# Two-layer transformer step: differential attention, gated mixing, cross-attention, convolutional feed-forward

A Trainium2 kernel in Tile, and a series of changes to it. Each change is traced through the code, then its result is given.

The kernel keeps the activations `x` feature-major in SBUF, as 8 blocks of 128 features by `T` = 546 columns: 512 prompt columns, a zeroed gap of 2 and 32 sample columns. Weights arrive as a fixed list of `units`; `emit_unit` loads one by DMA into a `raw` tile and splits it into high and low float32r parts in an `hl` tile, and `pop` hands units out in list order while prefetching up to 4. Most matrix products run on TensorE as three hi/lo terms into PSUM banks, and ScalarE, VectorE and GpSimd do the normalisations, softmax, gating and copies. Each layer runs four attention heads into the `og` tiles, two gated pairs into four more tiles, the `w_out` projection, cross-attention and the feed-forward block. The framework generates the semaphores from recorded reads and writes, and tiles of one tag share that tag's slots.

## The inputs

The reference program's inputs, by name, type and shape:

~~~text
x_prompt: float32 [1, 512, 1024]
x_sample: float32 [1, 32, 1024]
cache_da_k: float32 [2, 1, 256, 4, 2, 64]
cache_da_v: float32 [2, 1, 256, 4, 128]
cache_mem_k: float32 [2, 1, 256, 4, 256]
cache_mem_v: float32 [2, 1, 256, 4, 256]
state_ffn_conv: float32 [2, 1, 2, 2816]
mem_prompt: float32 [1, 256, 1024]
norm_mix_g: float32 [2, 1024]
w_in: float32 [2, 1024, 2560]
da_q_norm_g: float32 [2, 64]
da_k_norm_g: float32 [2, 64]
lambda_q1: float32 [2, 64]
lambda_k1: float32 [2, 64]
lambda_q2: float32 [2, 64]
lambda_k2: float32 [2, 64]
da_subln_g: float32 [2, 128]
gm_norm_g: float32 [2, 128]
gm_w_s: float32 [2, 4, 128, 128]
gm_b: float32 [2, 4, 128]
w_out: float32 [2, 1024, 1024]
norm_x_g: float32 [2, 1024]
norm_mem_g: float32 [2, 1024]
wq_c: float32 [2, 1024, 1024]
wk_c: float32 [2, 1024, 1024]
wv_c: float32 [2, 1024, 1024]
wo_c: float32 [2, 1024, 1024]
xq_norm_g: float32 [2, 256]
xk_norm_g: float32 [2, 256]
norm_ffn_g: float32 [2, 1024]
w_up: float32 [2, 1024, 5632]
conv_w: float32 [2, 3, 2816]
conv_b: float32 [2, 2816]
w_down: float32 [2, 2816, 1024]
~~~

## The kernel

This version passes the check below. Parts that the changes do not touch are left out, as marked.

~~~python
import math
from contextlib import ExitStack
import concourse.bass as bass
import concourse.tile as tile
from concourse import mybir
from concourse.masks import make_identity
from concourse._compat import with_exitstack
F32 = mybir.dt.float32
F32R = mybir.dt.float32r
I32 = mybir.dt.int32
AF = mybir.ActivationFunctionType
ALU = mybir.AluOpType
AX = mybir.AxisListType.X
DEPTH = 2
D = 1024
SP = 512
SS = 32
NH = 4
FF = 2816
NF = FF // 128
HF = NF // 2
EPS = 1e-6
T = 546
S0 = 514
NSPL = ((0, 256), (256, 290))
GC = 0.7978845608028654
NEG = -3.0e38
@with_exitstack
def encoder_step(ctx: ExitStack, tc: tile.TileContext, a, o):
    nc = tc.nc
    vec, act, pool, pe, sp = nc.vector, nc.scalar, nc.gpsimd, nc.tensor, nc.sync
    cp = ctx.enter_context(tc.tile_pool(name="const", bufs=1))
    wp = ctx.enter_context(tc.tile_pool(name="wts", bufs=1))
    gp = ctx.enter_context(tc.tile_pool(name="gen", bufs=1))
    tp = ctx.enter_context(tc.tile_pool(name="tmp", bufs=1))
    pp = ctx.enter_context(tc.tile_pool(name="ps", bufs=1, space=bass.MemoryType.PSUM))
    def psR(name):
        return pp.tile([128, 512], F32, tag="R", bufs=4, name=name)
    def psS(name):
        return pp.tile([128, 512], F32, tag="S", bufs=2, name=name)
    def psB(name):
        return pp.tile([128, 512], F32, tag="B", bufs=2, name=name)
    GB = {"og": 4, "kq": 4, "v": 3, "zr": 2, "e": 2, "p": 2, "t4": 2}
    def G(tag, shape, name, dt=F32):
        return gp.tile(shape, dt, tag=tag, bufs=GB[tag], name=name)
    def tmp(shape, name, tag="t", bufs=5, dt=F32):
        return tp.tile(shape, dt, tag=tag, bufs=bufs, name=name)
    ONCE = ("vx", "ve", "rx", "dgs", "ssm", "vm", "ss0", "sss", "ls")
    def tiny(shape, name, dt=F32):
        return tp.tile(shape, dt, tag="y_" + name, bufs=1 if name in ONCE else 2, name=name)
    f32 = lambda ap: ap.bitcast(F32)
    ident = cp.tile([128, 128], F32, name="ident")
    make_identity(nc, ident)
    ones = cp.tile([128, 128], F32, name="ones")
    vec.memset(ones, 1.0)
    rope = cp.tile([128, 2, 5, 16], F32, name="rope")
    sp.dma_start(out=rope, in_=a["rope"])
    x = cp.tile([128, 8, T], F32, name="x")
    hx = cp.tile([128, 8, 2, T], F32R, name="hx")
    xsm = cp.tile([128, 8, 64], F32R, name="xsm")
    units = []
    def build_units():
        for l in range(DEPTH):
            wi = a["w_in"][l]
            def ks(src, k0, n):
                return src[k0 * 128:(k0 + n) * 128].rearrange("(k p) c -> p k c", p=128)
            def two(tag, mat, cols):
                for k0 in (0, 4):
                    units.append((tag, [ks(mat[:, c:c + n], k0, 4) for c, n in cols], 4, sum(n for _, n in cols)))
            kq = lambda h: two(f"kq{h}", wi, [(512 + 128 * h, 128), (128 * h, 128)])
            v_ = lambda j: two(f"v{j}", wi, [(1024 + 256 * j, 256)])
            u_ = lambda j: two(f"u{j}", wi, [(1536 + 256 * j, 256)])
            gv = lambda j: two(f"gv{j}", wi, [(2048 + 256 * j, 256)])
            for f, i in ((kq, 0), (v_, 0), (kq, 1), (kq, 2), (v_, 1), (kq, 3), (gv, 0), (u_, 0), (gv, 1), (u_, 1)):
                f(i)
            for j in range(4):
                src = a["w_out"][l][:, 256 * j:256 * j + 256].rearrange("(b q k p) c -> q b p k c", b=2, q=2, p=128)
                for q in range(2):
                    units.append((f"wout{j}", [src[q, 0], src[q, 1]], 4, 256))
            for h in range(4):
                for nm in ("wq", "wk") if h == 0 else ("wk", "wq"):
                    two(f"{nm}{h}", a[nm + "_c"][l], [(256 * h, 256)])
                two(f"wv{h}", a["wv_c"][l], [(256 * h, 256)])
            for j in range(4):
                two(f"wo{j}", a["wo_c"][l], [(256 * j, 256)])
            for hf in range(2):
                for f in range(hf * HF, hf * HF + HF, 2):
                    w = 128 * min(2, hf * HF + HF - f)
                    for nm, c0 in (("g", 0), ("up", FF)):
                        two(f"{nm}{f}", a["w_up"][l], [(c0 + 128 * f, w)])
                for ct in range(8):
                    for k0, n in ((0, 8), (8, HF - 8)):
                        units.append((f"dn{hf}_{ct}", [ks(a["w_down"][l][:, 128 * ct:128 * ct + 128],
                                                          hf * HF + k0, n)], n, 128))
    gcol = {}
    wt = {}
    state = {"emitted": 0, "popped": 0}
    def emit_unit(i):
        tag, srcs, n, wc = units[i]
        raw = wp.tile([128, 1024], F32, tag="raw", bufs=3, name="raw")
        rv = raw[:, 0:n * wc].rearrange("p (k c) -> p k c", k=n)
        k0 = c0 = 0
        for v in srcs:
            kn, cn = v.shape[1], v.shape[2]
            sp.dma_start(out=rv[:, k0:k0 + kn, c0:c0 + cn], in_=v)
            k0, c0 = (k0, c0 + cn) if kn == n else (k0 + kn, c0)
        hl = wp.tile([128, 2, 1024], F32R, tag="hl", bufs=4, name="hl")
        act.copy(hl[:, 0, 0:n * wc], raw[:, 0:n * wc])
        vec.tensor_tensor(out=hl[:, 1, 0:n * wc], in0=raw[:, 0:n * wc], in1=f32(hl[:, 0, 0:n * wc]), op=ALU.subtract)
        hl = hl[:, :, 0:n * wc].rearrange("p j (k c) -> p j k c", k=n)
        wt[i] = hl
    def prefetch(upto):
        while state["emitted"] < min(upto, len(units)):
            emit_unit(state["emitted"])
            state["emitted"] += 1
    def pop(tag, n=2):
        i = state["popped"]
        prefetch(i + 4)
        res = []
        for j in range(i, i + n):
            assert units[j][0] == tag, (units[j][0], tag)
            res.append(wt.pop(j))
        state["popped"] = i + n
        return res
    def rsq(v, p, n, name):
        y, h, t = (tp.tile([128, n], F32, tag=f"{name}_{v}", bufs=2 if v == "y" else 1, name=name + v)
                   for v in "yht")
        yy, hh, tt = y[0:p, 0:n], h[0:p, 0:n], t[0:p, 0:n]
        vec.tensor_scalar(out=yy.bitcast(I32), in0=v.bitcast(I32), scalar1=-0.5, scalar2=1597463007.0,
                          op0=ALU.mult, op1=ALU.add)
        vec.tensor_scalar(out=hh, in0=v, scalar1=-0.5, scalar2=None, op0=ALU.mult)
        for _ in range(3):
            vec.tensor_tensor(out=tt, in0=yy, in1=yy, op=ALU.mult)
            vec.tensor_tensor(out=tt, in0=tt, in1=hh, op=ALU.mult)
            vec.scalar_tensor_tensor(out=yy, in0=tt, scalar=1.5, in1=yy, op0=ALU.add, op1=ALU.mult)
        return y
    def split(hi, lo, src):
        act.copy(hi, src)
        vec.tensor_tensor(out=lo, in0=src, in1=f32(hi), op=ALU.subtract)
    def gelu2(z, t):
        act.activation(out=t, in_=z, func=AF.Square, scale=math.sqrt(0.044715))
        vec.scalar_tensor_tensor(out=t, in0=t, scalar=1.0, in1=z, op0=ALU.add, op1=ALU.mult)
        act.activation(out=t, in_=t, func=AF.Tanh, scale=GC)
        vec.scalar_tensor_tensor(out=z, in0=t, scalar=1.0, in1=z, op0=ALU.add, op1=ALU.mult)
    ssq_t = {}
    def set_h(kt, g):
        xv = x[:, kt]
        act.activation(out=hx[:, kt, 0], in_=xv, func=AF.Copy, scale=g[:, kt:kt + 1])
        vec.scalar_tensor_tensor(out=hx[:, kt, 1], in0=xv, scalar=g[:, kt:kt + 1], in1=f32(hx[:, kt, 0]),
                                 op0=ALU.mult, op1=ALU.subtract)
        sq = tmp([128, T], "sqx")
        act.activation(out=sq, in_=xv, func=AF.Square)
        if kt == 0:
            ssq_t["x"] = G("t4", [128, T], "ssq")
            pool.tensor_copy(ssq_t["x"], sq)
        else:
            pool.tensor_tensor(out=ssq_t["x"], in0=ssq_t["x"], in1=sq, op=ALU.add)
    def update_x(kt, ps):
        for v, n0, nn in halves(ps):
            vec.tensor_tensor(out=x[:, kt, n0:n0 + nn], in0=v, in1=x[:, kt, n0:n0 + nn], op=ALU.add)
    def halves(ps):
        return [(ps[i][:, 0:nn], n0, nn) for i, (n0, nn) in enumerate(NSPL)]
    def psR2(name, n=0):
        f = psS if n % 3 == 2 else psR
        return [f(name + "a"), f(name + "b")]
    def x_stats(need_bc):
        ss = ssq_t["x"]
        ps = psB("pstat")
        for t in range(4):
            pe.matmul(out=ps[:, 2 * t:2 * t + 2], lhsT=ss[:, 128 * t:128 * t + 128], rhs=ones[:, 0:2],
                      start=True, stop=True)
        pe.matmul(out=ps[0:SS, 8:10], lhsT=ss[:, S0:T], rhs=ones[:, 0:2], start=True, stop=True)
        vx = tiny([128, 5], "vx")
        pool.memset(vx, 1.0)
# ... lines 175 to 187 left out
        for t in range(4):
            vec.tensor_scalar(out=dg[:, t], in0=ident, scalar1=r[:, t:t + 1], scalar2=None, op0=ALU.mult)
        vec.tensor_scalar(out=dgs, in0=ident[0:32, 0:32], scalar1=r[0:32, 4:5], scalar2=None, op0=ALU.mult)
        rbc = cp.tile([128, T], F32, tag="rbc", name="rbc")
        pool.memset(rbc[:, SP:S0], 0.0)
        for i in range(2):
            pb = psS("pbc")
# ... lines 195 to 200 left out
        return r, ve, rbc
    def proj_fm(ps, col, parts):
        for hl, ks, first, last in parts:
            for j, (kk, rh, rl) in enumerate(ks):
                for wpart, mv, st in ((0, rh, True), (0, rl, False), (1, rh, False)):
                    for n0, nn in NSPL:
                        pe.matmul(out=ps[0 if n0 == 0 else 1][:, 0:nn],
                                  lhsT=hl[:, wpart, kk, col * 128:col * 128 + 128],
                                  rhs=mv[:, n0:n0 + nn],
                                  start=first and j == 0 and st,
                                  stop=last and j == len(ks) - 1 and wpart == 1)
    def x_parts(w2):
        return [(w2[i], [(j, hx[:, 4 * i + j, 0], hx[:, 4 * i + j, 1]) for j in range(4)], i == 0, i == 1)
                for i in range(2)]
    def o_parts(w2, ob):
        return [(w2[i], [(j, ob[4 * i + j][:, 0], ob[4 * i + j][:, 1]) for j in range(4)], i == 0, i == 1)
                for i in range(2)]
    def tm_group(out, lh, ll, w2, k8=8):
        for k in range(k8):
            hl = w2[k // 4]
            pe.matmul(out=out, lhsT=lh(k), rhs=hl[:, 0, k % 4], start=(k == 0), stop=False)
            pe.matmul(out=out, lhsT=lh(k), rhs=hl[:, 1, k % 4], start=False, stop=False)
            pe.matmul(out=out, lhsT=ll(k), rhs=hl[:, 0, k % 4], start=False, stop=(k == k8 - 1))
    def proj_tm(w2):
        pr, pv = [], []
        for t in range(4):
# ... lines 227 to 239 left out
    def sum_s(ps, name):
        zt = tmp([32, 256], "zt", tag="zs1", bufs=1)
        zs = tmp([32, 256], name, tag="vs" if name == "vs" else "zs", bufs=2)
        act.copy(zt, ps[32:64, 0:256])
        vec.tensor_tensor(out=zs, in0=ps[0:32, 0:256], in1=zt, op=ALU.add)
        return zs
    LC = {}
    def load_consts(l):
        lam_init = 0.8 - 0.6 * math.exp(-0.3 * l)
        c = {}
        rows = tmp([128, 128], "rows")
        r0 = 0
        def rowload(src, n):
            nonlocal r0
            sp.dma_start(out=rows[r0:r0 + n], in_=src)
            r0 += n
            return r0 - n
        kp = lambda v: v.rearrange("(k p) -> k p", p=128)
        im = rowload(kp(a["norm_mix_g"][l]), 8)
        ix = rowload(kp(a["norm_x_g"][l]), 8)
        imem = rowload(kp(a["norm_mem_g"][l]), 8)
        iff = rowload(kp(a["norm_ffn_g"][l]), 8)
        isub = rowload(kp(a["da_subln_g"][l]), 1)
        ixq = rowload(kp(a["xq_norm_g"][l]), 2)
        icw = rowload(a["conv_w"][l].rearrange("j (f p) -> (j f) p", p=128), 3 * NF)
        icb = rowload(kp(a["conv_b"][l]), NF)
        igm = rowload(kp(a["gm_norm_g"][l]), 1)
        ps = psB("prow")
        pe.transpose(ps[:, 0:r0], rows[0:r0], ident[0:r0, 0:r0])
        cols = cp.tile([128, 128], F32, name=f"cols{l}")
        vec.tensor_copy(cols[:, 0:r0], ps[:, 0:r0])
        srow = tmp([2 * NF, 128], "srow")
        sp.dma_start(out=srow, in_=a["state_ffn_conv"][l, 0].rearrange("j (f p) -> (j f) p", p=128))
        ps = psB("prow")
        pe.transpose(ps[:, 0:2 * NF], srow, ident[0:2 * NF, 0:2 * NF])
        c["st"] = cp.tile([128, 2, NF], F32, name=f"st{l}")
        vec.tensor_copy(c["st"].rearrange("p j f -> p (j f)"), ps[:, 0:2 * NF])
        gcol.setdefault((l, "mix"), cols[:, im:im + 8])
        gcol[(l, "x")] = cols[:, ix:ix + 8]
        gcol[(l, "mem")] = cols[:, imem:imem + 8]
        gcol[(l, "ffn")] = cols[:, iff:iff + 8]
        c["sub"] = cp.tile([128, 1], F32, name=f"sub{l}")
        vec.tensor_scalar(out=c["sub"], in0=cols[:, isub:isub + 1], scalar1=1.0 - lam_init, scalar2=None,
                          op0=ALU.mult)
        c["gmc"] = cols[:, igm:igm + 1]
        c["xq"] = cols[:, ixq:ixq + 2]
        c["cw"] = cols[:, icw:icw + 3 * NF].rearrange("p (j f) -> p j f", f=NF)
        c["cb"] = cols[:, icb:icb + NF]
        lv = tmp([128, 4, 64], "lv")
        for i, n in enumerate(("lambda_q1", "lambda_k1", "lambda_q2", "lambda_k2")):
            sp.dma_start(out=lv[:, i], in_=a[n][l].partition_broadcast(128))
        lp = tmp([128, 2, 64], "lp")
        vec.tensor_tensor(out=lp, in0=lv[:, 0:4:2], in1=lv[:, 1:4:2], op=ALU.mult)
        ls = tiny([128, 2], "ls")
        vec.tensor_reduce(out=ls, in_=lp, axis=AX, op=ALU.add)
        act.activation(out=ls, in_=ls, func=AF.Exp)
        c["nlam"] = cp.tile([128, 1], F32, name=f"nlam{l}")
        vec.tensor_tensor(out=c["nlam"], in0=ls[:, 1:2], in1=ls[:, 0:1], op=ALU.subtract)
        vec.tensor_scalar(out=c["nlam"], in0=c["nlam"], scalar1=-lam_init, scalar2=None, op0=ALU.add)
        LC[l] = c
    def load_consts2(l):
        c = LC[l]
        c["gkq"] = cp.tile([128, 2, 64], F32, tag="gkq", name="gkq")
        for i, n in enumerate(("da_k_norm_g", "da_q_norm_g")):
            sp.dma_start(out=c["gkq"][:, i], in_=a[n][l].partition_broadcast(128))
        c["gmg"] = cp.tile([128, 128], F32, tag="gmg", name="gmg")
        sp.dma_start(out=c["gmg"], in_=a["gm_norm_g"][l].partition_broadcast(128))
        c["gmb"] = cp.tile([128, 4, 128], F32, tag="gmb", name="gmb")
        sp.dma_start(out=c["gmb"].rearrange("p g t -> p (g t)"),
                     in_=a["gm_b"][l].rearrange("g t -> (g t)").partition_broadcast(128))
    def norm_rope(z, p, nt, ss, rs, c, t0):
        z16 = z.rearrange("p t (m d) -> p (t m) d", d=64)
        vec.tensor_tensor(out=z16, in0=z16, in1=rs.unsqueeze(2).to_broadcast([p, 4 * nt, 64]), op=ALU.mult)
# ... lines 313 to 327 left out
    def do_kq(l, h, ve):
        c = LC[l]
        pr, pv, prs = proj_tm(pop(f"kq{h}"))
        z = G("zr", [128, 4, 256], "z")
        sq = G("t4", [128, 4, 256], "sq")
        for i in range(2):
            act.copy(z[:, 2 * i:2 * i + 2], pv[i])
            act.activation(out=sq[:, 2 * i:2 * i + 2], in_=pv[i], func=AF.Square)
        zs = sum_s(prs, "zs")
        sqs = tmp([32, 256], "sqs", tag="zs1", bufs=1)
        act.activation(out=sqs, in_=zs, func=AF.Square)
        ss = tiny([128, 20], "ss")
        pool.memset(ss[:, 16:20], 1.0)
        vec.tensor_reduce(out=ss[:, 0:16], in_=sq.rearrange("p t (m d) -> p (t m) d", d=64), axis=AX, op=ALU.add)
        vec.tensor_reduce(out=ss[0:32, 16:20], in_=sqs.rearrange("p (m d) -> p m d", d=64), axis=AX, op=ALU.add)
        s5 = ss.rearrange("p (t m) -> p t m", m=4)
        vec.scalar_tensor_tensor(out=s5, in0=s5, scalar=1.0 / 64, in1=ve.unsqueeze(2).to_broadcast([128, 5, 4]),
                                 op0=ALU.mult, op1=ALU.add)
        rs = rsq(ss, 128, 20, "rk")
        norm_rope(z, 128, 4, None, rs[:, 0:16], c, 0)
        norm_rope(zs.unsqueeze(1), 32, 1, None, rs[0:32, 16:20], c, 4)
        sp.dma_start(out=o["dkp"][l, 0, :, h].rearrange("(t p) m d -> p t (m d)", p=128), in_=z[:, :, 0:128])
        sp.dma_start(out=o["dks"][l, 0, :, h].rearrange("p m d -> p (m d)"), in_=zs[:, 0:128])
        return z, zs
    def kq_T(l, h, z, zs):
        kT = G("kq", [128, 2, 512], "kT", F32R)
        qT = G("kq", [128, 2, 512], "qT", F32R)
        for half, dst in ((0, kT), (1, qT)):
            ps = psR("ptr")
            for t in range(4):
                pe.transpose(ps[:, 128 * t:128 * t + 128], z[:, t, 128 * half:128 * half + 128], ident)
            if half == 0:
                split(dst[:, 0], dst[:, 1], ps)
            else:
                act.activation(out=dst[:, 0], in_=ps, func=AF.Copy, scale=0.125)
                vec.scalar_tensor_tensor(out=dst[:, 1], in0=ps, scalar=0.125, in1=f32(dst[:, 0]),
                                         op0=ALU.mult, op1=ALU.subtract)
        ck = tmp([128, 2, 128], "ck", tag="ck", bufs=1)
        sp.dma_start(out=ck, in_=a["cache_da_k"][l, 0, :, h].rearrange("(t p) m d -> p t (m d)", p=128))
        ps = psR("ptrs")
        for t in range(2):
            pe.transpose(ps[:, 128 * t:128 * t + 128], ck[:, t], ident)
        for half in range(2):
            pe.transpose(ps[:, 256 + 32 * half:288 + 32 * half], zs[:, 128 * half:128 * half + 128],
                         ident[0:32, 0:32])
        skq = tmp([128, 320], "skq", tag="skq", bufs=2)
        act.copy(skq[:, 0:288], ps[:, 0:288])
        act.activation(out=skq[:, 288:320], in_=ps[:, 288:320], func=AF.Copy, scale=0.125)
        return kT, qT, skq
    def do_v(l, hp, r):
        pr, _, prs = proj_tm(pop(f"v{hp}"))
        vr = G("v", [128, 4, 256], "vr")
        for t in range(4):
            act.activation(out=vr[:, t], in_=pr[t], func=AF.Copy, scale=r[:, t:t + 1])
        zs = sum_s(prs, "vs")
        vec.tensor_scalar(out=zs, in0=zs, scalar1=r[0:32, 4:5], scalar2=None, op0=ALU.mult)
        hv = 2 * hp
        sp.dma_start(out=o["dvp"][l, 0, :, hv:hv + 2].rearrange("(t p) h d -> p t (h d)", p=128), in_=vr)
        sp.dma_start(out=o["dvs"][l, 0, :, hv:hv + 2].rearrange("p h d -> p (h d)"), in_=zs)
        return [(vr[:, :, 128 * j:128 * j + 128], zs[:, 128 * j:128 * j + 128]) for j in range(2)]
    def softmax_diff(ps, p, n, e, c, name, npad=None):
# ... lines 389 to 391 left out
        for m in range(2):
            vec.tensor_reduce(out=mx[0:p, m:m + 1], in_=ps[m][0:p, 0:n], axis=AX, op=ALU.max, negate=True)
            act.activation(out=e[0:p, m, 0:n], in_=ps[m][0:p, 0:n], func=AF.Exp, bias=mx[0:p, m:m + 1],
                           accum_out=sm[0:p, m:m + 1])
        vec.reciprocal(out=ri[0:p, 0:1], in_=sm[0:p, 1:2])
# ... lines 397 to 400 left out
        return sm
    def take_o(po, p, ot, ss):
        junk = tmp([128, 128], "junk", tag="oh", bufs=1)
        act.copy(ot, po)
        act.activation(out=junk[0:p], in_=po, func=AF.Square, accum_out=ss)
    def subnorm(ot, sso, s0, p, n, name):
        s2 = tiny([128, 4], "s2" + name)
        vec.scalar_tensor_tensor(out=s2[0:p, 0:n], in0=s0, scalar=EPS, in1=s0, op0=ALU.mult, op1=ALU.mult)
        vec.scalar_tensor_tensor(out=s2[0:p, 0:n], in0=sso, scalar=1.0 / 128, in1=s2[0:p, 0:n],
                                 op0=ALU.mult, op1=ALU.add)
        r = rsq(s2[0:p, 0:n], p, n, "ro" + name)
        for i in range(n):
            act.activation(out=ot[:, i], in_=ot[:, i], func=AF.Copy, scale=r[0:p, i:i + 1])
    def do_attn(l, h, kqs, vv, og, st):
        c = LC[l]
        kT, qT, skq = kqs
        vh, vs = vv
        s0 = tiny([128, 4], "s0")
        sso = tiny([128, 4], "sso")
        ot = tmp([128, 4, 128], "ot", tag="ot", bufs=1)
        for i in range(4):
# ... lines 422 to 424 left out
            for m in range(2):
                ps.append(psS("pS"))
                pr = slice(64 * m, 64 * m + 64)
                q0 = 128 * i
                for j, (qa, kb) in enumerate(((0, 0), (0, 1), (1, 0))):
# ... lines 430 to 433 left out
            sm = softmax_diff(ps, 128, n, e, c, "")
            pool.tensor_copy(s0[:, i:i + 1], sm[:, 0:1])
            pt = psB("paT")
            for b in range(i + 1):
                pe.transpose(pt[:, 128 * b:128 * b + 128], e[:, 0, 128 * b:128 * b + 128], ident)
            aT = G("p", [128, 512], "aT")
            act.copy(aT[:, 0:n], pt[:, 0:n])
# ... lines 441 to 444 left out
            take_o(po[:, 0:128], 128, ot[:, i], sso[:, i:i + 1])
        subnorm(ot, sso, s0, 128, 4, "")
        pt = psB("poT")
        for i in range(4):
            pe.transpose(pt[:, 128 * i:128 * i + 128], ot[:, i], ident)
        g = og[h]
        act.activation(out=g[:, 0, 0:SP], in_=pt, func=AF.Copy, scale=c["sub"])
        vec.scalar_tensor_tensor(out=g[:, 1, 0:SP], in0=pt, scalar=c["sub"], in1=f32(g[:, 0, 0:SP]),
                                 op0=ALU.mult, op1=ALU.subtract)
        cv = tmp([128, 2, 128], "cv", tag="cv", bufs=1)
        sp.dma_start(out=cv, in_=a["cache_da_v"][l, 0, :, h].rearrange("(t p) d -> p t d", p=128))
        ps = []
        for m in range(2):
            ps.append(psS("pSs"))
            pr = slice(64 * m, 64 * m + 64)
            pe.matmul(out=ps[m][0:32, 0:288], lhsT=skq[pr, 288:320], rhs=skq[pr, 0:288],
                      start=True, stop=True)
        e = G("e", [32, 2, 288], "es")
        sm = softmax_diff(ps, 32, 288, e, c, "s")
        pool.tensor_copy(st["s0"][:, h:h + 1], sm[0:32, 0:1])
        pt = psB("paTs")
        for b in range(2):
            pe.transpose(pt[:, 32 * b:32 * b + 32], e[:, 0, 128 * b:128 * b + 128], ident[0:32, 0:32])
        pe.transpose(pt[0:32, 64:96], e[:, 0, 256:288], ident[0:32, 0:32])
        aT = tmp([128, 96], "aTs", tag="aTs", bufs=1)
        vec.tensor_copy(aT[:, 0:64], pt[:, 0:64])
        vec.tensor_copy(aT[0:32, 64:96], pt[0:32, 64:96])
        po = psB("pos")
        for b in range(2):
            pe.matmul(out=po[0:32, 0:128], lhsT=aT[:, 32 * b:32 * b + 32], rhs=cv[:, b], start=(b == 0), stop=False)
        pe.matmul(out=po[0:32, 0:128], lhsT=aT[0:32, 64:96], rhs=vs, start=False, stop=True)
        take_o(po[0:32, 0:128], 32, st["o"][:, h], st["ss"][:, h:h + 1])
    def do_attn_sample_end(l, hp, og, st):
        c = LC[l]
        hs = slice(2 * hp, 2 * hp + 2)
        subnorm(st["o"][:, hs], st["ss"][:, hs], st["s0"][:, hs], 32, 2, "s")
        pt = psB("posT")
        for h in range(2):
            pe.transpose(pt[:, 32 * h:32 * h + 32], st["o"][:, 2 * hp + h], ident[0:32, 0:32])
        for h in range(2):
            p1 = pt[:, 32 * h:32 * h + 32]
            g = og[2 * hp + h]
            act.activation(out=g[:, 0, S0:T], in_=p1, func=AF.Copy, scale=c["sub"])
            vec.scalar_tensor_tensor(out=g[:, 1, S0:T], in0=p1, scalar=c["sub"], in1=f32(g[:, 0, S0:T]),
                                     op0=ALU.mult, op1=ALU.subtract)
    def load_ws(l):
        w = tmp([128, 4, 128], "ws")
        sp.dma_start(out=w, in_=a["gm_w_s"][l].rearrange("g t s -> t g s"))
        pool.affine_select(out=w, in_=w, compare_op=ALU.is_ge, fill=0.0, base=0,
                           pattern=[[0, 4], [-1, 128]], channel_multiplier=1)
        ps = psB("pws")
        for g in range(4):
            pe.transpose(ps[:, 128 * g:128 * g + 128], w[:, g], ident)
        ws = tmp([128, 4, 128], "wsT", tag="c2", bufs=3)
        act.copy(ws, ps.rearrange("p (g t) -> p g t", g=4))
        return ws
    def do_gv(l, j, r):
        c = LC[l]
        pr, _, prs = proj_tm(pop(f"gv{j}"))
        z = G("zr", [128, 4, 256], "gz")
        t1 = G("t4", [128, 4, 256], "gt")
        for t in range(4):
            act.activation(out=z[:, t], in_=pr[t], func=AF.Copy,
                           scale=r[:, t:t + 1])
        zs = sum_s(prs, "gzs")
        vec.tensor_scalar(out=zs, in0=zs, scalar1=r[0:32, 4:5], scalar2=None, op0=ALU.mult)
        t1s = tmp([32, 256], "gts", tag="zs1", bufs=1)
        ss = tiny([128, 10], "gss")
        pool.memset(ss[:, 8:10], 1.0)
        gelu2(z, t1)
        gelu2(zs, t1s)
        z8 = z.rearrange("p t (g c) -> p (t g) c", c=128)
        zs2 = zs.rearrange("p (g c) -> p g c", c=128)
        for b in range(8):
            act.activation(out=t1[:, b // 2, 128 * (b % 2):128 * (b % 2) + 128], in_=z8[:, b], func=AF.Square,
                           accum_out=ss[:, b:b + 1])
        for b in range(2):
            act.activation(out=t1s[:, 128 * b:128 * b + 128], in_=zs2[:, b], func=AF.Square,
                           accum_out=ss[0:32, 8 + b:9 + b])
        vec.tensor_scalar(out=ss, in0=ss, scalar1=1.0 / 128, scalar2=4 * EPS, op0=ALU.mult, op1=ALU.add)
        rs = rsq(ss, 128, 10, "rg")
        for b in range(8):
            act.activation(out=z8[:, b], in_=z8[:, b], func=AF.Copy, scale=rs[:, b:b + 1])
        vec.tensor_tensor(out=zs2, in0=zs2, in1=rs[0:32, 8:10].unsqueeze(2).to_broadcast([32, 2, 128]), op=ALU.mult)
        vec.tensor_tensor(out=t1s.rearrange("p (g c) -> p g c", c=128), in0=zs.rearrange("p (g c) -> p g c", c=128),
                          in1=c["gmg"][0:32].unsqueeze(1).to_broadcast([32, 2, 128]), op=ALU.mult)
        sp.dma_start(out=o["gvs"][l, 0, :, 2 * j:2 * j + 2].rearrange("p g c -> p (g c)"), in_=t1s)
        return z, zs
    def do_gate(l, j, vn, zs, ws):
        c = LC[l]
        res = []
        for jj in range(2):
            g = 2 * j + jj
            s = tmp([128, T], "s")
            pg = psR("pg")
            for n in range(4):
                pe.matmul(out=pg[:, 128 * n:128 * n + 128], lhsT=vn[:, n, 128 * jj:128 * jj + 128], rhs=ws[:, g],
                          start=True, stop=True)
            vec.scalar_tensor_tensor(out=s[:, 0:SP].rearrange("p (n t) -> p n t", n=4),
                                     in0=pg.rearrange("p (n t) -> p n t", n=4), scalar=c["gmc"],
                                     in1=c["gmb"][:, g:g + 1].to_broadcast([128, 4, 128]),
                                     op0=ALU.mult, op1=ALU.add)
            pool.memset(s[:, SP:S0], 0.0)
            res.append(s)
        pgs = psR("pgs")
        for jj in range(2):
            g = 2 * j + jj
            pe.matmul(out=pgs[:, 32 * jj:32 * jj + 32], lhsT=zs[:, 128 * jj:128 * jj + 128], rhs=ws[0:32, g, 0:32],
                      start=True, stop=True)
        for jj in range(2):
            vec.scalar_tensor_tensor(out=res[jj][:, S0:T], in0=pgs[:, 32 * jj:32 * jj + 32], scalar=c["gmc"],
                                     in1=c["gmb"][:, 2 * j + jj, 0:32], op0=ALU.mult, op1=ALU.add)
        return res
    def do_u(j, w2, rbc):
        ps = psR2("pu")
        proj_fm(ps, j, x_parts(w2))
        u = tmp([128, T], "u")
        t1 = tmp([128, T], "ut")
        for v, n0, nn in halves(ps):
            vec.tensor_tensor(out=u[:, n0:n0 + nn], in0=v, in1=rbc[:, n0:n0 + nn], op=ALU.mult)
        gelu2(u, t1)
        return u
    def gated(u, s, g):
        vec.scalar_tensor_tensor(out=u, in0=u, scalar=0.5, in1=s, op0=ALU.mult, op1=ALU.mult)
        split(g[:, 0], g[:, 1], u)
    def do_memT(l):
        mt = []
        raws = []
        ssm = tiny([128, 2], "ssm")
        for t in range(2):
            raw = G("e", [128, 1024], "mraw")
            sp.dma_start(out=raw, in_=a["mem_prompt"][0, 128 * t:128 * t + 128])
            raws.append(raw)
            sq = G("t4", [128, 1024], "msq")
            act.activation(out=sq, in_=raw, func=AF.Square, accum_out=ssm[:, t:t + 1])
        vec.tensor_scalar(out=ssm, in0=ssm, scalar1=1.0 / D, scalar2=EPS, op0=ALU.mult, op1=ALU.add)
        rm = rsq(ssm, 128, 2, "rm")
        vm = tiny([128, 2], "vm")
        vec.tensor_scalar(out=vm, in0=ssm, scalar1=EPS, scalar2=None, op0=ALU.mult)
        for q in range(4):
            m = G("kq", [128, 2, 2, 256], "memT", F32R)
            for kk in range(2):
                ps = psB("pmt")
                kt = 2 * q + kk
                for t in range(2):
                    pe.transpose(ps[:, 128 * t:128 * t + 128], raws[t][:, 128 * kt:128 * kt + 128], ident)
                g = gcol[(l, "mem")][:, kt:kt + 1]
                act.activation(out=m[:, 0, kk], in_=ps[:, 0:256], func=AF.Copy, scale=g)
                vec.scalar_tensor_tensor(out=m[:, 1, kk], in0=ps[:, 0:256], scalar=g, in1=f32(m[:, 0, kk]),
                                         op0=ALU.mult, op1=ALU.subtract)
            mt.append(m)
        return mt, rm, vm
    def mem_proj(h, kind, mt):
        w2 = pop(f"{kind}{h}")
        ps = psR("pm")
        for t in range(2):
            tm_group(ps[:, 256 * t:256 * t + 256], lambda k: mt[k // 2][:, 0, k % 2, 128 * t:128 * t + 128],
                     lambda k: mt[k // 2][:, 1, k % 2, 128 * t:128 * t + 128], w2)
        return ps
# ... lines 604 to 641 left out
    def do_mem_v(l, h, mt, rm):
        ps = mem_proj(h, "wv", mt)
        m = tmp([128, 2, 256], "mv")
        for t in range(2):
            act.activation(out=m[:, t], in_=ps[:, 256 * t:256 * t + 256], func=AF.Copy, scale=rm[:, t:t + 1])
        sp.dma_start(out=o["mvp"][l, 0, :, h].rearrange("(t p) d -> p t d", p=128), in_=m)
        mv = G("t4", [128, 2, 2, 256], "mvs", F32R)
        split(mv[:, 0], mv[:, 1], m)
        return mv
# ... lines 651 to 684 left out
    def do_cross_scores(h, mk, cmT, qq):
        q, qs, rq, nrq = qq
        P = []
# ... lines 688 to 757 left out
    ATAGS = (["og"] * 4 + ["kq"] * 4 + ["v"] * 3, ["zr"] * 2 + ["e"] * 2 + ["p"] * 2 + ["t4"] + ["og"] * 4)
    COTAGS = ["og"] * 4 + ["zr"] * 2 + ["e"] * 2
    def do_ffn(l, rbc, after):
# ... lines 761 to 763 left out
        for hf in range(2):
            av = []
            for f0 in range(hf * HF, hf * HF + HF, 2):
# ... lines 767 to 769 left out
                for f in fs:
# ... lines 771 to 784 left out
                    for jj in (1, 0):
                        vec.scalar_tensor_tensor(out=ct, in0=gb[:, jj:jj + T], scalar=c["cw"][:, jj, f:f + 1],
                                                 in1=ct, op0=ALU.mult, op1=ALU.add)
                    act.activation(out=th, in_=ct, func=AF.Tanh, scale=0.5)
                    vec.scalar_tensor_tensor(out=ct, in0=th, scalar=1.0, in1=ct, op0=ALU.add, op1=ALU.mult)
                    cc.append(ct)
                wu = pop(f"up{f0}")
                for f in fs:
                    ps = psR2("pfu", cnt)
                    cnt += 1
                    proj_fm(ps, f - f0, x_parts(wu))
                    up = tmp([128, T], "up")
                    for v, n0, nn in halves(ps):
# ... lines 798 to 800 left out
                    split(at[:, 0], at[:, 1], up)
                    av.append(at)
            for ct in range(8):
                w2 = pop(f"dn{hf}_{ct}")
                ps = psR2("pfd", cnt)
                cnt += 1
                proj_fm(ps, 0, [(w2[0], [(k, av[k][:, 0], av[k][:, 1]) for k in range(8)], True, False),
                                (w2[1], [(k, av[8 + k][:, 0], av[8 + k][:, 1]) for k in range(HF - 8)], False, True)])
                update_x(ct, ps)
                if hf == 1:
# ... lines 811 to 813 left out
            pt = psB("pfc")
            pe.transpose(pt[0:4 * NF, 0:128], fc.rearrange("p j f -> p (j f)"), ident)
            fo = tmp([128, 128], "fo", tag="oh", bufs=1)
            vec.tensor_copy(fo[0:4 * NF], pt[0:4 * NF, 0:128])
            sp.dma_start(out=o["fcp"][l, 0].rearrange("j (f p) -> (j f) p", p=128), in_=fo[0:2 * NF])
            sp.dma_start(out=o["fcs"][l, 0].rearrange("j (f p) -> (j f) p", p=128), in_=fo[2 * NF:4 * NF])
    def final_x(kt):
        t2 = x[:, kt]
        pt = psB("pyT")
        for t in range(4):
            pe.transpose(pt[:, 128 * t:128 * t + 128], t2[:, 128 * t:128 * t + 128], ident)
        pts = psB("pyTs")
        pe.transpose(pts[0:32, 0:128], t2[:, S0:T], ident)
        y = tmp([128, 4, 128], "y")
        ys = tmp([32, 128], "ys")
        act.copy(y, pt.rearrange("p (t c) -> p t c", t=4))
        act.copy(ys, pts[0:32, 0:128])
        sp.dma_start(out=o["yp"][0, :, 128 * kt:128 * kt + 128].rearrange("(t p) c -> p t c", p=128), in_=y)
        sp.dma_start(out=o["ys"][0, :, 128 * kt:128 * kt + 128], in_=ys)
    build_units()
    XT = ["og"] * 4 + ["zr"]
    xin = []
    for t in range(5):
        xt = G(XT[t], [128 if t < 4 else 32, 1024], "xin")
        sp.dma_start(out=xt, in_=a["x_prompt"][0, 128 * t:128 * t + 128] if t < 4 else a["x_sample"][0])
        xin.append(xt)
    mrow = tmp([8, 128], "mrow")
    sp.dma_start(out=mrow, in_=a["norm_mix_g"][0].rearrange("(k p) -> k p", p=128))
    pm = psB("pmr")
    pe.transpose(pm[:, 0:8], mrow, ident[0:8, 0:8])
    gcol[(0, "mix")] = cp.tile([128, 8], F32, name="gmix0")
    vec.tensor_copy(gcol[(0, "mix")], pm[:, 0:8])
    prefetch(4)
    for kt in range(8):
        ps = psR2("pxin")
        cs = slice(128 * kt, 128 * kt + 128)
        for t in range(4):
            pe.transpose(ps[t // 2][:, 128 * (t % 2):128 * (t % 2) + 128], xin[t][:, cs], ident)
        vec.memset(ps[1][:, 256:258], 0.0)
        pe.transpose(ps[1][:, 258:290], xin[4][:, cs], ident[0:32, 0:32])
        for i, (v, n0, nn) in enumerate(halves(ps)):
            (vec.tensor_copy if i else act.copy)(x[:, kt, n0:n0 + nn], v)
        set_h(kt, gcol[(0, "mix")])
    load_consts(0)
    for l in range(DEPTH):
        load_consts2(l)
        for part in range(2):
            pool.tensor_copy(xsm[:, :, 32 * part:32 * part + 32], f32(hx[:, :, part, S0:T]))
        r, ve, rbc = x_stats(True)
        og = [G("og", [128, 2, T], "og", F32R) for _ in range(4)]
        for t in og:
            pool.memset(f32(t[:, :, SP:S0]), 0.0)
        st = {"o": tmp([32, 4, 128], "so", tag="so", bufs=1), "s0": tiny([32, 4], "ss0"),
              "ss": tiny([32, 4], "sss")}
        zk = [None] * 4
        vv = [None] * 4
        ws = load_ws(l)
        zk[0] = do_kq(l, 0, ve)
        vv[0:2] = do_v(l, 0, r)
        kqs = kq_T(l, 0, *zk[0])
        do_attn(l, 0, kqs, vv[0], og, st)
        zk[1] = do_kq(l, 1, ve)
        zk[2] = do_kq(l, 2, ve)
        kqs = kq_T(l, 1, *zk[1])
        do_attn(l, 1, kqs, vv[1], og, st)
        do_attn_sample_end(l, 0, og, st)
        vv[2:4] = do_v(l, 1, r)
        kqs = kq_T(l, 2, *zk[2])
        do_attn(l, 2, kqs, vv[2], og, st)
        zk[3] = do_kq(l, 3, ve)
        vn = do_gv(l, 0, r)
        kqs = kq_T(l, 3, *zk[3])
        do_attn(l, 3, kqs, vv[3], og, st)
        do_attn_sample_end(l, 1, og, st)
        og += [G("kq", [128, 2, T], "gg", F32R) for _ in range(4)]
        vns = [vn]
        for jp in range(2):
            w2 = pop(f"u{jp}")
            us = [do_u(j, w2, rbc) for j in range(2)]
            if jp == 0:
                vns.append(do_gv(l, 1, r))
            gate = do_gate(l, jp, *vns[jp], ws)
            for j in range(2):
                gated(us[j], gate[j], og[4 + 2 * jp + j])
        if l + 1 < DEPTH:
            load_consts(l + 1)
        LC[l]["xkg"] = cp.tile([128, 256], F32, tag="gkq", name="xkg")
        sp.dma_start(out=LC[l]["xkg"], in_=a["xk_norm_g"][l].partition_broadcast(128))
        for j in range(4):
            w2 = pop(f"wout{j}")
            for i in range(2):
                ps = psR2("pwo")
                proj_fm(ps, i, o_parts(w2, [og[k] for k in (0, 1, 4, 5, 2, 3, 6, 7)]))
                update_x(2 * j + i, ps)
                set_h(2 * j + i, gcol[(l, "x")])
        mt, rm, vm = do_memT(l)
        _, ve, _ = x_stats(False)
        co = []
        for h in range(4):
            if h == 0:
                qq = do_cross_q(l, h, ve)
            mk, cmT = do_mem_k(l, h, mt, vm)
            if h > 0:
                qq = do_cross_q(l, h, ve)
            pT, pTs = do_cross_scores(h, mk, cmT, qq)
            mv = do_mem_v(l, h, mt, rm)
            for dc in range(2):
                t = G(COTAGS[2 * h + dc], [128, 2, T], "co", F32R)
                pool.memset(f32(t[:, :, SP:S0]), 0.0)
                co.append(t)
            do_cross_out(l, h, mv, pT, pTs, co)
        for j in range(4):
            w2 = pop(f"wo{j}")
            for i in range(2):
                ps = psR2("pwc")
                proj_fm(ps, i, o_parts(w2, co))
                update_x(2 * j + i, ps)
                set_h(2 * j + i, gcol[(l, "ffn")])
        _, _, rbc = x_stats(True)
        if l + 1 < DEPTH:
            do_ffn(l, rbc, lambda kt: set_h(kt, gcol[(l + 1, "mix")]))
        else:
            do_ffn(l, rbc, final_x)
_INS = ["x_prompt", "x_sample", "cache_da_k", "cache_da_v", "cache_mem_k", "cache_mem_v", "state_ffn_conv",
        "mem_prompt", "norm_mix_g", "w_in", "da_q_norm_g", "da_k_norm_g", "lambda_q1", "lambda_k1", "lambda_q2",
        "lambda_k2", "da_subln_g", "gm_norm_g", "gm_w_s", "gm_b", "w_out", "norm_x_g", "norm_mem_g", "wq_c",
        "wk_c", "wv_c", "wo_c", "xq_norm_g", "xk_norm_g", "norm_ffn_g", "w_up", "conv_w", "conv_b", "w_down"]
_OUTS = [("yp", (1, SP, D)), ("ys", (1, SS, D)), ("dkp", (DEPTH, 1, SP, 4, 2, 64)), ("dvp", (DEPTH, 1, SP, 4, 128)),
# ... lines 942 to 954 left out
def kernel(**inputs):
# ... lines 956 to 964 left out
    for name, v in feeds.items():
        arrays[f"in_{name}_dram"] = v
        ins[name] = nc.dram_tensor(f"in_{name}_dram", v.shape, _mybir.dt.from_np(v.dtype), kind="ExternalInput").ap()
    for name, shape in _OUTS:
        outs[name] = nc.dram_tensor(f"out_{name}_dram", shape, F32, kind="ExternalOutput").ap()
# ... lines 970 to 974 left out
~~~

## The check

Each version is built for the chip and then run in the instruction-level simulator with its race detector on. The run must end, and the outputs must be finite and agree with the reference within bounds. A version can fail by a data race (a PSUM bank conflict among them), a semaphore race, a deadlock, NaN or inf, wrong values, a read of memory that it has not written, or a refusal by the build. The simulator fills memory that was never written with NaN and refuses most reads of bytes that still belong to an earlier tile. Tile gives a tile its slot at its first write; tiles of one tag take their slots in the order in which the code first writes them, while other ready work may be reordered; a deadlock over slots is found when the kernel is built.

## Change 1, to the kernel above

~~~diff
--- before.py
+++ after.py
@@ -890,11 +890,11 @@
         for jp in range(2):
             w2 = pop(f"u{jp}")
             us = [do_u(j, w2, rbc) for j in range(2)]
-            if jp == 0:
-                vns.append(do_gv(l, 1, r))
-            gate = do_gate(l, jp, *vns[jp], ws)
+            gate = do_gate(l, jp, *vn, ws)
             for j in range(2):
                 gated(us[j], gate[j], og[4 + 2 * jp + j])
+            if jp == 0:
+                vn = do_gv(l, 1, r)
         if l + 1 < DEPTH:
             load_consts(l + 1)
         LC[l]["xkg"] = cp.tile([128, 256], F32, tag="gkq", name="xkg")
~~~

The change calls `do_gv(l, 1, r)` after the first pass's `do_gate` and `gated` instead of before them, and passes the gate a rebound `vn` in place of `vns[jp]`. Two things are to be checked: whether the tags passed to `pop` still follow the order in `units`, and whether each `do_gate` reads its own pair's `vn` tiles, with every slot of `zr`, `zs` and `t` obtainable in the new order.

`build_units` appends `(gv, 0), (u_, 0), (gv, 1), (u_, 1)` at the end of its first list, two units each. The new code pops `gv0` in `vn = do_gv(l, 0, r)`, `u0` at pass 0's `pop(f"u{jp}")`, `gv1` in the relocated `do_gv`, then `u1`. The assert in `pop` meets the expected tag every time.

`do_gv` returns `z, zs`. Pass 0's `do_gate(l, jp, *vn, ws)` gets the pair of `do_gv(l, 0, r)`; the rebinding stands after that call and after `gated`, so pass 1 gets the second pair.

`zr` has 2 slots, and after head 2's `z` its next owners, in order of first write, are head 3's `z`, pair 0's `gz` and pair 1's. The third can take the slot of head 3's `z`, whose last readers, the transposes in `kq_T(l, 3, *zk[3])` and the `dkp` DMA, come earlier and need nothing of pair 1. `zs`, also 2 slots, sees the same three owners. In `t`, a pass writes `u`, `ut`, `u`, `ut`, `s`, `s`: six tiles in 5 slots, and both `ut` tiles are dead after `gelu2`, before any `s`.

Verdict: it passes the check.

Result: the version passed the check.

## Change 2, on top of change 1

~~~diff
--- before.py
+++ after.py
@@ -66,7 +66,7 @@
                 return src[k0 * 128:(k0 + n) * 128].rearrange("(k p) c -> p k c", p=128)
             def two(tag, mat, cols):
                 for k0 in (0, 4):
-                    units.append((tag, [ks(mat[:, c:c + n], k0, 4) for c, n in cols], 4, sum(n for _, n in cols)))
+                    units.append((tag, [ks(mat[:, c:c + n], k0, 4) for c, n in cols], 4, 256))
             kq = lambda h: two(f"kq{h}", wi, [(512 + 128 * h, 128), (128 * h, 128)])
             v_ = lambda j: two(f"v{j}", wi, [(1024 + 256 * j, 256)])
             u_ = lambda j: two(f"u{j}", wi, [(1536 + 256 * j, 256)])
@@ -74,9 +74,7 @@
             for f, i in ((kq, 0), (v_, 0), (kq, 1), (kq, 2), (v_, 1), (kq, 3), (gv, 0), (u_, 0), (gv, 1), (u_, 1)):
                 f(i)
             for j in range(4):
-                src = a["w_out"][l][:, 256 * j:256 * j + 256].rearrange("(b q k p) c -> q b p k c", b=2, q=2, p=128)
-                for q in range(2):
-                    units.append((f"wout{j}", [src[q, 0], src[q, 1]], 4, 256))
+                two(f"wout{j}", a["w_out"][l], [(256 * j, 256)])
             for h in range(4):
                 for nm in ("wq", "wk") if h == 0 else ("wk", "wq"):
                     two(f"{nm}{h}", a[nm + "_c"][l], [(256 * h, 256)])
@@ -97,13 +95,14 @@
     state = {"emitted": 0, "popped": 0}
     def emit_unit(i):
         tag, srcs, n, wc = units[i]
+        wc = sum(v.shape[2] for v in srcs)
         raw = wp.tile([128, 1024], F32, tag="raw", bufs=3, name="raw")
         rv = raw[:, 0:n * wc].rearrange("p (k c) -> p k c", k=n)
-        k0 = c0 = 0
+        c = 0
         for v in srcs:
-            kn, cn = v.shape[1], v.shape[2]
-            sp.dma_start(out=rv[:, k0:k0 + kn, c0:c0 + cn], in_=v)
-            k0, c0 = (k0, c0 + cn) if kn == n else (k0 + kn, c0)
+            w = v.shape[2]
+            sp.dma_start(out=rv[:, :, c:c + w], in_=v)
+            c += w
         hl = wp.tile([128, 2, 1024], F32R, tag="hl", bufs=4, name="hl")
         act.copy(hl[:, 0, 0:n * wc], raw[:, 0:n * wc])
         vec.tensor_tensor(out=hl[:, 1, 0:n * wc], in0=raw[:, 0:n * wc], in1=f32(hl[:, 0, 0:n * wc]), op=ALU.subtract)
@@ -474,19 +473,17 @@
             pe.matmul(out=po[0:32, 0:128], lhsT=aT[:, 32 * b:32 * b + 32], rhs=cv[:, b], start=(b == 0), stop=False)
         pe.matmul(out=po[0:32, 0:128], lhsT=aT[0:32, 64:96], rhs=vs, start=False, stop=True)
         take_o(po[0:32, 0:128], 32, st["o"][:, h], st["ss"][:, h:h + 1])
-    def do_attn_sample_end(l, hp, og, st):
+    def do_attn_sample_end(l, og, st):
         c = LC[l]
-        hs = slice(2 * hp, 2 * hp + 2)
-        subnorm(st["o"][:, hs], st["ss"][:, hs], st["s0"][:, hs], 32, 2, "s")
+        subnorm(st["o"], st["ss"], st["s0"], 32, 4, "s")
         pt = psB("posT")
-        for h in range(2):
-            pe.transpose(pt[:, 32 * h:32 * h + 32], st["o"][:, 2 * hp + h], ident[0:32, 0:32])
-        for h in range(2):
+        for h in range(4):
+            pe.transpose(pt[:, 32 * h:32 * h + 32], st["o"][:, h], ident[0:32, 0:32])
+        for h in range(4):
             p1 = pt[:, 32 * h:32 * h + 32]
-            g = og[2 * hp + h]
-            act.activation(out=g[:, 0, S0:T], in_=p1, func=AF.Copy, scale=c["sub"])
-            vec.scalar_tensor_tensor(out=g[:, 1, S0:T], in0=p1, scalar=c["sub"], in1=f32(g[:, 0, S0:T]),
-                                     op0=ALU.mult, op1=ALU.subtract)
+            act.activation(out=og[h][:, 0, S0:T], in_=p1, func=AF.Copy, scale=c["sub"])
+            vec.scalar_tensor_tensor(out=og[h][:, 1, S0:T], in0=p1, scalar=c["sub"],
+                                     in1=f32(og[h][:, 0, S0:T]), op0=ALU.mult, op1=ALU.subtract)
     def load_ws(l):
         w = tmp([128, 4, 128], "ws")
         sp.dma_start(out=w, in_=a["gm_w_s"][l].rearrange("g t s -> t g s"))
@@ -876,7 +873,6 @@
         zk[2] = do_kq(l, 2, ve)
         kqs = kq_T(l, 1, *zk[1])
         do_attn(l, 1, kqs, vv[1], og, st)
-        do_attn_sample_end(l, 0, og, st)
         vv[2:4] = do_v(l, 1, r)
         kqs = kq_T(l, 2, *zk[2])
         do_attn(l, 2, kqs, vv[2], og, st)
@@ -884,9 +880,8 @@
         vn = do_gv(l, 0, r)
         kqs = kq_T(l, 3, *zk[3])
         do_attn(l, 3, kqs, vv[3], og, st)
-        do_attn_sample_end(l, 1, og, st)
+        do_attn_sample_end(l, og, st)
         og += [G("kq", [128, 2, T], "gg", F32R) for _ in range(4)]
-        vns = [vn]
         for jp in range(2):
             w2 = pop(f"u{jp}")
             us = [do_u(j, w2, rbc) for j in range(2)]
~~~

The change loads `w_out` through `two`, computes `wc` in `emit_unit` from the sources, and merges the two `do_attn_sample_end` calls into one over four heads. Two things are to be checked: whether the row block in each `wout` unit's k position matches the `og` tile that `o_parts` pairs with it, and whether `st` holds all four heads' values when the single `subnorm` reads it.

`two(f"wout{j}", a["w_out"][l], [(256 * j, 256)])` makes two units with `k0` 0 and 4. Unit 0 holds 128-row blocks 0, 1, 2, 3 of `w_out`, and unit 1 holds 4, 5, 6, 7. `o_parts` pairs k position j of unit i with `ob[4 * i + j]`, and the call still passes `[og[k] for k in (0, 1, 4, 5, 2, 3, 6, 7)]`. In the version it starts from, the `(b q k p)` split put blocks 0, 1, 4, 5 in unit 0 and 2, 3, 6, 7 in unit 1, so block i met `og[i]`. Now blocks 2 and 3 meet `og[4]` and `og[5]`, and blocks 4 and 5 meet `og[2]` and `og[3]`. Four of eight products join the wrong features.

Each `do_attn` writes column `h` of `st["s0"]`, `st["o"]` and `st["ss"]`. All four calls precede the single `do_attn_sample_end`, so its `subnorm` over 4 reads written values.

All shapes agree, so nothing is refused. `update_x` adds the wrong sums to `x` in layer 0, and `yp`, `ys` and layer 1's self-attention keys and values inherit them.

Verdict: it gives wrong values.

Result: the version gave wrong values.

~~~text
output 0 (1, 512, 1024): relative error 9.485e-01 (under 2e-2 is asked for); farthest at (0, 245, 841): -5.774673938751221 for 3.5928707122802734
output 1 (1, 32, 1024): relative error 9.012e-01 (under 2e-2 is asked for); farthest at (0, 30, 288): -2.1931729316711426 for 6.688571453094482
output 2 (2, 1, 512, 4, 2, 64): relative error 5.442e-01 (under 2e-2 is asked for); farthest at (1, 0, 321, 2, 1, 59): -2.9048492908477783 for 1.4358772039413452
output 3 (2, 1, 512, 4, 128): relative error 5.411e-01 (under 2e-2 is asked for); farthest at (1, 0, 252, 3, 34): -2.8572022914886475 for 1.238592505455017
output 4 (2, 1, 256, 4, 256): relative error 6.045e-07 (under 2e-2 is asked for); farthest at (0, 0, 243, 2, 212): -3.8790066242218018 for -3.878999710083008
[cut]
~~~

## Change 3, on top of change 1

~~~diff
--- before.py
+++ after.py
@@ -66,7 +66,7 @@
                 return src[k0 * 128:(k0 + n) * 128].rearrange("(k p) c -> p k c", p=128)
             def two(tag, mat, cols):
                 for k0 in (0, 4):
-                    units.append((tag, [ks(mat[:, c:c + n], k0, 4) for c, n in cols], 4, sum(n for _, n in cols)))
+                    units.append((tag, [ks(mat[:, c:c + n], k0, 4) for c, n in cols], 4, 256))
             kq = lambda h: two(f"kq{h}", wi, [(512 + 128 * h, 128), (128 * h, 128)])
             v_ = lambda j: two(f"v{j}", wi, [(1024 + 256 * j, 256)])
             u_ = lambda j: two(f"u{j}", wi, [(1536 + 256 * j, 256)])
@@ -74,9 +74,7 @@
             for f, i in ((kq, 0), (v_, 0), (kq, 1), (kq, 2), (v_, 1), (kq, 3), (gv, 0), (u_, 0), (gv, 1), (u_, 1)):
                 f(i)
             for j in range(4):
-                src = a["w_out"][l][:, 256 * j:256 * j + 256].rearrange("(b q k p) c -> q b p k c", b=2, q=2, p=128)
-                for q in range(2):
-                    units.append((f"wout{j}", [src[q, 0], src[q, 1]], 4, 256))
+                two(f"wout{j}", a["w_out"][l], [(256 * j, 256)])
             for h in range(4):
                 for nm in ("wq", "wk") if h == 0 else ("wk", "wq"):
                     two(f"{nm}{h}", a[nm + "_c"][l], [(256 * h, 256)])
@@ -97,13 +95,14 @@
     state = {"emitted": 0, "popped": 0}
     def emit_unit(i):
         tag, srcs, n, wc = units[i]
+        wc = sum(v.shape[2] for v in srcs)
         raw = wp.tile([128, 1024], F32, tag="raw", bufs=3, name="raw")
         rv = raw[:, 0:n * wc].rearrange("p (k c) -> p k c", k=n)
-        k0 = c0 = 0
+        c = 0
         for v in srcs:
-            kn, cn = v.shape[1], v.shape[2]
-            sp.dma_start(out=rv[:, k0:k0 + kn, c0:c0 + cn], in_=v)
-            k0, c0 = (k0, c0 + cn) if kn == n else (k0 + kn, c0)
+            w = v.shape[2]
+            sp.dma_start(out=rv[:, :, c:c + w], in_=v)
+            c += w
         hl = wp.tile([128, 2, 1024], F32R, tag="hl", bufs=4, name="hl")
         act.copy(hl[:, 0, 0:n * wc], raw[:, 0:n * wc])
         vec.tensor_tensor(out=hl[:, 1, 0:n * wc], in0=raw[:, 0:n * wc], in1=f32(hl[:, 0, 0:n * wc]), op=ALU.subtract)
@@ -474,19 +473,17 @@
             pe.matmul(out=po[0:32, 0:128], lhsT=aT[:, 32 * b:32 * b + 32], rhs=cv[:, b], start=(b == 0), stop=False)
         pe.matmul(out=po[0:32, 0:128], lhsT=aT[0:32, 64:96], rhs=vs, start=False, stop=True)
         take_o(po[0:32, 0:128], 32, st["o"][:, h], st["ss"][:, h:h + 1])
-    def do_attn_sample_end(l, hp, og, st):
+    def do_attn_sample_end(l, og, st):
         c = LC[l]
-        hs = slice(2 * hp, 2 * hp + 2)
-        subnorm(st["o"][:, hs], st["ss"][:, hs], st["s0"][:, hs], 32, 2, "s")
+        subnorm(st["o"], st["ss"], st["s0"], 32, 4, "s")
         pt = psB("posT")
-        for h in range(2):
-            pe.transpose(pt[:, 32 * h:32 * h + 32], st["o"][:, 2 * hp + h], ident[0:32, 0:32])
-        for h in range(2):
+        for h in range(4):
+            pe.transpose(pt[:, 32 * h:32 * h + 32], st["o"][:, h], ident[0:32, 0:32])
+        for h in range(4):
             p1 = pt[:, 32 * h:32 * h + 32]
-            g = og[2 * hp + h]
-            act.activation(out=g[:, 0, S0:T], in_=p1, func=AF.Copy, scale=c["sub"])
-            vec.scalar_tensor_tensor(out=g[:, 1, S0:T], in0=p1, scalar=c["sub"], in1=f32(g[:, 0, S0:T]),
-                                     op0=ALU.mult, op1=ALU.subtract)
+            act.activation(out=og[h][:, 0, S0:T], in_=p1, func=AF.Copy, scale=c["sub"])
+            vec.scalar_tensor_tensor(out=og[h][:, 1, S0:T], in0=p1, scalar=c["sub"],
+                                     in1=f32(og[h][:, 0, S0:T]), op0=ALU.mult, op1=ALU.subtract)
     def load_ws(l):
         w = tmp([128, 4, 128], "ws")
         sp.dma_start(out=w, in_=a["gm_w_s"][l].rearrange("g t s -> t g s"))
@@ -876,7 +873,6 @@
         zk[2] = do_kq(l, 2, ve)
         kqs = kq_T(l, 1, *zk[1])
         do_attn(l, 1, kqs, vv[1], og, st)
-        do_attn_sample_end(l, 0, og, st)
         vv[2:4] = do_v(l, 1, r)
         kqs = kq_T(l, 2, *zk[2])
         do_attn(l, 2, kqs, vv[2], og, st)
@@ -884,9 +880,8 @@
         vn = do_gv(l, 0, r)
         kqs = kq_T(l, 3, *zk[3])
         do_attn(l, 3, kqs, vv[3], og, st)
-        do_attn_sample_end(l, 1, og, st)
+        do_attn_sample_end(l, og, st)
         og += [G("kq", [128, 2, T], "gg", F32R) for _ in range(4)]
-        vns = [vn]
         for jp in range(2):
             w2 = pop(f"u{jp}")
             us = [do_u(j, w2, rbc) for j in range(2)]
@@ -903,7 +898,7 @@
             w2 = pop(f"wout{j}")
             for i in range(2):
                 ps = psR2("pwo")
-                proj_fm(ps, i, o_parts(w2, [og[k] for k in (0, 1, 4, 5, 2, 3, 6, 7)]))
+                proj_fm(ps, i, o_parts(w2, og))
                 update_x(2 * j + i, ps)
                 set_h(2 * j + i, gcol[(l, "x")])
         mt, rm, vm = do_memT(l)
~~~

The change loads `w_out` through `two`, passes `og` unpermuted to `o_parts`, computes `wc` in `emit_unit`, and normalises all four sample heads in one `do_attn_sample_end`. Two things are to be checked: whether each `wout` row block meets the `og` tile holding the same features, and whether `emit_unit` writes by DMA every column of `raw` that it then reads, including for the narrow last `g` and `up` units.

`two` gives each `wout` pair `k0` 0 and 4, so unit 0 carries 128-row blocks 0 to 3 and unit 1 carries 4 to 7. `o_parts` pairs position j of unit i with `ob[4 * i + j]`, and `ob` is now `og` itself, so block i meets `og[i]`. The version it starts from made the same pairs: `(b q k p)` put blocks 0, 1, 4, 5 and then 2, 3, 6, 7 in its units, against `og` in that same order.

`emit_unit` sets `wc` to the summed source widths, and every source spans all `n` k blocks. A `kq` unit has two sources of 128, written at columns 0:128 and 128:256 of 4 blocks. The last `g` and `up` units of a half have `w` = 128 because `HF` is 11; the recorded 256 is overridden, and one DMA fills all of `raw[:, 0:512]`, exactly what `act.copy` reads. A `dn` unit fills 8 or 3 blocks of 128.

The single `subnorm` follows all four `do_attn` calls, and its transposes use columns 0:128 of one `posT` tile.

Verdict: it passes the check.

Result: the version passed the check.

## Change 4, on top of change 3

~~~diff
--- before.py
+++ after.py
@@ -95,14 +95,13 @@
     state = {"emitted": 0, "popped": 0}
     def emit_unit(i):
         tag, srcs, n, wc = units[i]
-        wc = sum(v.shape[2] for v in srcs)
         raw = wp.tile([128, 1024], F32, tag="raw", bufs=3, name="raw")
         rv = raw[:, 0:n * wc].rearrange("p (k c) -> p k c", k=n)
-        c = 0
+        k0 = c0 = 0
         for v in srcs:
-            w = v.shape[2]
-            sp.dma_start(out=rv[:, :, c:c + w], in_=v)
-            c += w
+            kn, cn = v.shape[1], v.shape[2]
+            sp.dma_start(out=rv[:, k0:k0 + kn, c0:c0 + cn], in_=v)
+            k0, c0 = (k0, c0 + cn) if kn == n else (k0 + kn, c0)
         hl = wp.tile([128, 2, 1024], F32R, tag="hl", bufs=4, name="hl")
         act.copy(hl[:, 0, 0:n * wc], raw[:, 0:n * wc])
         vec.tensor_tensor(out=hl[:, 1, 0:n * wc], in0=raw[:, 0:n * wc], in1=f32(hl[:, 0, 0:n * wc]), op=ALU.subtract)
~~~

The change makes `emit_unit` take `wc` from the `units` entry and place sources by a `k0`, `c0` walk instead of summing source widths. Two things are to be checked: whether the walk sets the two column pieces of a `kq` unit side by side across all four k blocks, and whether the DMAs write all of `raw[:, 0:n * wc]` for every unit before `act.copy` reads it.

A `kq` unit has `n` = 4 and two sources with `kn` = 4 and `cn` = 128. Since `kn == n`, the walk keeps `k0` at 0 and moves `c0` from 0 to 128, so the two pieces lie side by side in all four blocks. This place holds.

`two` records the constant 256 as the unit's width, and `emit_unit` now uses that number. With `HF` = 11, `w = 128 * min(2, hf * HF + HF - f)` is 128 at f = 10, so unit `g10` of layer 0 is the first whose sources together are narrower than its entry. `rv` is 4 blocks of 256, and the DMA writes only columns 0:128 of each, 512 of 1024. `act.copy(hl[:, 0, 0:n * wc], raw[:, 0:n * wc])` then reads all 1024. `raw` has 3 slots, every earlier unit filled its whole tile, and so columns 128:256 of each block still belong to an earlier `raw` tile.

The read is refused there. For f = f0 = 10, the printed `up` call passes `f - f0` = 0 as `col` and its matmuls read only columns 0:128, so there a chip would copy stale words without using them.

Verdict: it reads memory that it has not written, or goes out of bounds.

Result: the version read memory that it had not written, or went out of bounds.

~~~text
RuntimeError: Attempt to read data for sbuf tensor raw_7024 (id: 721) accessed memory that's potentially conflicting with
  - raw_6767 (line 98, id: 705)
~~~
